# Hybrid decoder step: chunked recurrence, sparse attention, gated merge and feed-forward

A Trainium2 kernel in Tile, and a series of changes to it. Each change is traced through the code, then its result is given.

The kernel runs 512 prompt tokens and 64 sample tokens through a recurrent branch, an attention branch, a gated merge and a feed-forward block. Four head pairs go through `rw_chain`, which walks eight chunks with small matmuls and pulls projection work from generators between them; `TURNS` then interleaves attention heads, sample steps and compressed-key steps. TensorE multiplies operands split into a high and a low part, VectorE and ScalarE empty the PSUM banks, GpSimd does elementwise work in SBUF, and gates and projections wait in DRAM scratch. Tags in the pools `base`, `held`, `slots` and `psum` fix which tiles share a slot, and the `banks` table maps each use to a PSUM bank. The framework derives all semaphores from the tile accesses, and a few manual edges order work on one engine.

## The inputs

The reference program's inputs, by name, type and shape:

~~~text
x_prompt: float32 [1, 512, 1024]
x_sample: float32 [8, 8, 1024]
cache_cmp_kv: float32 [1, 20, 128, 2, 2, 64]
cache_slc_kv: float32 [1, 20, 128, 2, 2, 64]
cache_win_kv: float32 [1, 8, 256, 2, 2, 64]
state_rwkv: float32 [1, 8, 8, 64, 64]
state_rwkv_shift: float32 [1, 8, 1824]
page_table: int32 [8, 2]
g_mix: float32 [1, 1024]
w_in: float32 [1, 1024, 5176]
rwkv_mu: float32 [1, 1824]
rwkv_w0: float32 [1, 512]
rwkv_w_decay: float32 [1, 64, 512]
rwkv_a0: float32 [1, 512]
rwkv_w_aaa: float32 [1, 64, 512]
rwkv_w_gate: float32 [1, 160, 512]
rwkv_k_k: float32 [1, 512]
rwkv_k_a: float32 [1, 512]
rwkv_r_k: float32 [1, 8, 64]
rwkv_ln_w: float32 [1, 512]
rwkv_ln_b: float32 [1, 512]
nsa_pe_cmp: float32 [1, 2, 32, 64]
nsa_w_cmp1: float32 [1, 2, 32, 64, 128]
nsa_w_cmp2: float32 [1, 2, 128, 64]
w_br_rwkv: float32 [1, 512, 1024]
w_br_nsa: float32 [1, 512, 1024]
w_out: float32 [1, 1024, 1024]
g_ffn: float32 [1, 1024]
w_ffn_gate: float32 [1, 1024, 2816]
w_ffn_up: float32 [1, 1024, 2816]
w_ffn_down: float32 [1, 2816, 1024]
g_final: float32 [1024]
~~~

## The kernel

This version passes the check below. Parts that the changes do not touch are left out, as marked.

~~~python
import math
from contextlib import ExitStack
from itertools import cycle
from collections import deque
import numpy as np
import concourse.bass as bass
import concourse.tile as tile
from concourse import mybir
from concourse._compat import with_exitstack
F32 = mybir.dt.float32
F32R = mybir.dt.float32r
BF16 = mybir.dt.bfloat16
I32 = mybir.dt.int32
AF = mybir.ActivationFunctionType
ALU = mybir.AluOpType
AX = mybir.AxisListType
D = 1024
T = 512
DB = 8
DT = 8
TS = DB * DT
NTOK = T + TS
HALF = NTOK // 2
DFF = 2816
NFF = DFF // 128
NEGBIG = -1e30
KAPPA = 0.5 * math.exp(-0.5)
GN_EPS = 64e-5
EPS = 1e-6
C_R, C_WLO, C_K, C_V, C_ALO, C_GLO = 0, 512, 576, 1088, 1600, 1664
C_Q, C_KC, C_VC, C_KS, C_VS, C_KW, C_VW, C_GN = 1824, 2336, 2464, 2592, 2720, 2848, 2976, 3104
C_GR, C_GA = 3128, 4152
def shape_constants():
# ... lines 34 to 41 left out
    gp = np.tile(np.concatenate([strict, incl], 1), (2, 1))
    gs = np.tile(np.concatenate([strict * same, incl * same], 1), (2, 1))
# ... lines 44 to 47 left out
    pos = np.concatenate([np.arange(T), np.tile(256 + np.arange(DT), DB)]).astype(f)
# ... lines 49 to 80 left out
    bm = (np.arange(8)[None, :] == ((r % 64) // 8)[:, None]).astype(f)
    return {
        "k_mat": mat,
        "k_tab": tab,
        "k_cmp": cmp_p,
        "k_smn": smn,
        "k_smc": smc,
        "k_sel": sel.reshape(64, 512),
        "k_hb": np.concatenate([hsel, bm], 1).astype(f),
    }
FILL = (12, 0, 6, 2)
PULL = (3, 5, 3, 2)
TURNS = 'hhasAbsshsBShh3hssshshss'
@with_exitstack
def tile_hybrid_step(ctx: ExitStack, tc: tile.TileContext, I: dict, O: dict):
    nc = tc.nc
    MM = nc.tensor.matmul
    TR = nc.tensor.transpose
    V = nc.vector
    A = nc.scalar
    G = nc.gpsimd
    n_names = [0]
    scratch = ctx.enter_context(tc.tile_pool(name="scratch", bufs=1, space=bass.MemoryType.DRAM))
    def nm(s):
        n_names[0] += 1
        return f"{s}_{n_names[0]}"
    class Pool:
        def __init__(self, name, side="left", space=None):
            kw = {"space": space} if space else {"side": side}
            self.cm = tc.tile_pool(name=name, bufs=1, reuse_waits="tile", **kw)
            self.p = self.cm.__enter__()
        def close(self):
            self.cm.__exit__(None, None, None)
        def t(self, cols, name, tag=None, bufs=1, dt=F32):
            return self.p.tile([128, cols], dt, name=nm(name), tag=tag or name, bufs=bufs)
    psum = Pool("psum", space=bass.MemoryType.PSUM)
    banks = {t_: cycle(b) for t_, b in {
        "pd": (0, 1), "ps": (2, 3), "c0": (4, 5), "c1": (6, 7),
        "pS": (0, 1), "pT": (4, 5), "acc": (2,), "pc": (3,), "s0": (6,), "s1": (7,),
        "pdm": (3, 6, 7, 0, 1, 2), "pdf": (0, 1, 2, 3), "pss": (4, 5), "psf": (6, 7)}.items()}
    def PS(tag, name="ps"):
        return psum.p.tile([128, 512], F32, name=nm(name), tag=f"b{next(banks[tag])}", bufs=1)
    def f(ap):
        return ap.bitcast(F32)
    def dma(out, in_, eng=None):
        (eng or nc.sync).dma_start(out, in_)
    def tt(e, out, a, b, op):
        e.tensor_tensor(out, a, b, op)
    def bc(ap, shape):
        return ap.to_broadcast(shape)
    def half(a):
        return slice(a * HALF, (a + 1) * HALF)
    def cut(a):
        return slice(a * 256, 256 + a * 320)
    base = Pool("base")
    ident, vec, dvec, cst = base.t(128, "ident"), base.t(64, "vec"), base.t(16, "dvec"), base.t(4, "cst")
    ones_r = base.t(128, "ones_r", dt=F32R)
    npow = base.t(32, "npow")
    c_eps, c_ln = (cst[:, i:i + 1] for i in range(2))
    def C(cols=NTOK, name="c", dt=F32):
        return base.t(592, name, "c", 3, dt)[:, 0:cols]
    def tiny(name="tiny"):
        return base.t(48, name, "tiny", 8)
    mat, bones = base.t(256, "mat"), base.t(128, "bones", dt=F32R)
    gmask = (mat[:, 0:128], mat[:, 128:256])
    kcmp, khb = base.t(132, "kcmp"), base.t(16, "khb")
    ident_b, causal_b = base.t(128, "ident_b", dt=BF16), base.t(128, "causal_b", dt=BF16)
    gt = base.t(120, "gt")
    held = Pool("held")
    yr = [held.t(NTOK, "yr", "yr", 4) for _ in range(4)]
    slots = Pool("slots")
    def narrow(tag, name, cols=NTOK, dt=F32):
        p = held if tag in ("o4", "o5", "o6", "o7") else slots
        return p.t(NTOK, name, tag, 1, dt)[:, 0:cols]
    def wide(tag, name, cols=2 * NTOK, dt=F32):
        return slots.t(2 * NTOK, name, tag, 1, dt)[:, 0:cols]
    def block(tag, name, dt=F32):
        return slots.t(10 * NTOK, name, tag, 1, dt)
    hx = [(narrow(f"h{2 * k}", "hh", dt=F32R), narrow(f"h{2 * k + 1}", "hl", dt=F32R)) for k in range(8)]
    scanm, g0 = (narrow(n_, n_) for n_ in ("scanm", "g0"))
    lw, la, g1 = (narrow(n_, n_, dt=F32R) for n_ in ("tw", "la", "g1"))
    shT, so = base.t(15 * 8, "shT"), base.t(15 * 9, "so")
    xp, xsm = I["x_prompt"][0], I["x_sample"].rearrange("b t d -> (b t) d")
    def load_x(t_, j):
# ... lines 165 to 180 left out
    RP = [[(C_WLO, 0, 64), (C_ALO, 64, 64)], [(C_GLO, 0, 128)], [(C_GLO + 128, 0, 32)]]
# ... lines 182 to 207 left out
    def vc(i):
        return vec[:, i:i + 1]
    def rms_scale(st, n, width):
        V.tensor_scalar(st[0:n, 8:8 + width], st[0:n, 0:width], 1.0 / D, EPS, ALU.mult, ALU.add)
        tt(G, st[0:n, 16:16 + width], st[0:n, 8:8 + width], npow[0:n, 0:width], ALU.pow)
    ORDER = mybir.DependencyInfo(mybir.DependencyClass.NoSync, mybir.DependencyReason.DATA)
    def behind(i_, after):
        tc.add_manual_dep(i_.ins, after.ins.name, ORDER, reason="order of the engine's work")
# ... lines 216 to 266 left out
    def wload(fill):
        raw = base.t(1024, "wraw", "wraw", 2)
        fill(raw)
        return raw
    def wsplit(fill, n, hi_lo=None, raw=None, e=(A.copy, V)):
        raw = raw or wload(fill)
        hi, lo = hi_lo or (base.t(1024, "whi", "whi", 2, F32R), base.t(1024, "wlo", "wlo", 2, F32R))
        e[0](hi[:, 0:n], raw[:, 0:n])
        tt(e[1], lo[:, 0:n], raw[:, 0:n], f(hi[:, 0:n]), ALU.subtract)
        return hi, lo
    def wfill(src, pieces, kt=8):
        def fill(raw):
            r = raw[:, 0:kt * 128].rearrange("p (k c) -> p k c", c=128)
            for (c0, off, n) in pieces:
                dma(r[:, :, off:off + n], src[:, c0:c0 + n].rearrange("(k p) c -> p k c", p=128))
        return fill
    def wcols(src, pieces, kt=8, **kw):
        hi, lo = wsplit(wfill(src, pieces, kt), kt * 128, **kw)
        return [(hi[:, k * 128:k * 128 + 128], lo[:, k * 128:k * 128 + 128]) for k in range(kt)]
    anchor = [None]
    def mm3(pt, ws, xs, c, first=True, last=True):
        n, w_ = len(ws), c.stop - c.start
        for k in range(n):
            (wh, wl), (xh, xl) = ws[k], xs[k]
            for j, (w, x) in enumerate(((wh, xh), (wh, xl), (wl, xh))):
                i_ = MM(pt[:, 0:w_], lhsT=w, rhs=x[:, c], start=first and k == 0 and j == 0,
                        stop=last and k == n - 1 and j == 2)
                if j == 0 and anchor[0] is not None:
                    behind(i_, anchor[0])
    def dense(ws, xs, evac, tag="pd"):
        for a in range(2):
            pt = PS(tag, "pd")
            mm3(pt, ws, xs, half(a))
            evac(half(a), pt[:, 0:HALF])
    def split_act(src, hi, lo, scale=None, e=None):
        if scale is None:
            A.copy(hi, src)
            tt(e or V, lo, src, f(hi), ALU.subtract)
        else:
            A.mul(hi, src, scale)
            V.scalar_tensor_tensor(lo, src, scale, f(hi), ALU.mult, ALU.subtract)
    w_in, ahead, early = I["w_in"][0], {}, {}
    def proj(pieces, evac):
        ws = ahead.pop(pieces[0][0], None) or wcols(w_in, pieces, raw=early.pop(pieces[0][0], None))
        for a in range(2):
# ... lines 312 to 315 left out
            evac(cut(a), pt[:, 0:cut(a).stop - cut(a).start])
    def small_mm(terms, evac, tag="ps"):
        for a in range(2):
            pt = PS(tag, "sm")
            for i, (l, r) in enumerate(terms):
                MM(pt[:, 0:HALF], lhsT=l, rhs=r[:, half(a)], start=i == 0, stop=i == len(terms) - 1)
            evac(half(a), pt[:, 0:HALF])
# ... lines 323 to 343 left out
    def lora_gate(x, pe):
        A.activation(g0, x, AF.Tanh, scale=0.5)
        G.tensor_scalar(g0, g0, 0.5, 0.5, ALU.mult, ALU.add)
# ... lines 347 to 362 left out
    tiles, have = deque(), {}
    def pull(n):
        while n and tiles:
            if next(tiles[0], 1) is None:
                n -= 1
            else:
                tiles.popleft()
# ... lines 370 to 373 left out
    LORA_REST = [(C_GLO + 128, 0, 32), (C_GN, 32, 96)]
    def lora_tiles():
        xs = lambda: C(name="xs")
        for ti, (pieces, then) in enumerate(((RP[0], lora_decay), (RP[1], lora_gate),
                                             (LORA_REST, lora_rest))):
            tiles.append(shifted(pieces, ti, xs, then))
    def pair_tiles(i):
        for n_, b0, new in (("k", 7, lambda: narrow("o0", f"k{i}")), ("r", 3, lambda: narrow("o7", f"r{i}")),
                            ("v", 11, lambda: C(name="v"))):
            def then(x, pe, n_=n_):
                have[n_, i] = x
            tiles.append(shifted(RP[b0 + i], b0 + i, new, then))
    def chunks(ap):
        return ap.rearrange("p (c s) -> p c s", s=64)
    state, inv, bks = [], [], []
    def rw_tiles():
        state.extend(block(x, "state") for x in "XY")
        inv.extend(wide(x, x) for x in ("im", "iw"))
        bks.extend(wide(x, x) for x in ("bk0", "bk1"))
    def rw_state_tiles(i):
        t_ = state[i % 2]
        S = {"i": i, "par": i % 2, "ct": f"c{i % 2}"}
        w = 2 * NTOK
        S["ag"] = [t_[:, h * w:h * w + w].rearrange("p (c x) -> p c x", c=9) for h in range(2)]
        for k, n_ in ((2, "gb"), (3, "bt"), (4, "sv")):
            S[n_] = t_[:, k * w:k * w + w].rearrange("p (c h x) -> p c h x", c=9, h=2)
        S["lam"] = slots.t(32, "lam", "lam", 2).rearrange("p (h c) -> p h c", h=2)
        return S
    def rw_operands(S, i):
        cols = slice(i * 128, i * 128 + 128)
        k = need("k", i)
        kk, k2 = narrow("o1", "kk"), narrow("o2", "k2")
        A.activation(k2, k, AF.Square, scale=vc(V_KK + i))
        kh_, kl_ = narrow("o5", "k2h", dt=F32R), narrow("o6", "k2l", dt=F32R)
        split_act(k2, kh_, kl_)
        small_mm([(bones, kh_), (bones, kl_)], lambda c, ss: V.tensor_scalar(k2[:, c], ss, 1e-24, None, ALU.max))
        th, a = narrow("o3", "th"), narrow("o4", "a")
        raw, w = slots.t(128, "wr"), slots.t(384, "wl", "wg0", 1, F32R)
        for q, name in ((slice(0, 64), "rwkv_w_decay"), (slice(64, 128), "rwkv_w_aaa")):
            dma(raw[q], I[name][0][:, cols])
            c = slice(q.start * 2, q.start * 2 + 128)
            for q2 in (slice(0, 64), slice(64, 128)):
                behind(A.copy(w[q2, c], raw[q]), have["lora"])
            tt(V, w[q, 256:384], raw[q], f(w[q, c]), ALU.subtract)
        small_mm([(w[:, 0:128], lw), (w[0:64, 256:384], lw[0:64])],
                 lambda c, z: A.activation(th[:, c], z, AF.Tanh, bias=dvec[:, i:i + 1], scale=0.5))
        small_mm([(w[:, 128:256], la), (w[64:128, 256:384], la[64:128])],
                 lambda c, z: A.activation(a[:, c], z, AF.Tanh, bias=dvec[:, 4 + i:5 + i], scale=0.5))
        G.tensor_scalar(th, th, 1.0, None, ALU.add)
        cum, en = narrow("o5", "cum"), narrow("o6", "en")
        V.tensor_tensor_scan(cum, scanm, th, 0.0, ALU.mult, ALU.add)
        tt(G, th, cum, th, ALU.subtract)
# ... lines 426 to 439 left out
        V.scalar_tensor_tensor(k2, r, vc(V_RK + i), kh, ALU.mult, ALU.mult)
        bv = yr[i]
        small_mm([(f(bones), k2)], lambda c, pb: tt(V, bv[:, c], pb, v[:, c], ALU.mult))
        for c0 in (0, 4, 8):
            m = min(4, 9 - c0)
# ... lines 445 to 480 left out
    NU = 18
    def rw_inverse(S):
        d1 = scratch.tile([2, NU, 2, 16, 16], F32, name=nm(f"d1p{S['i']}"), tag="d1", bufs=2)
        d2 = scratch.tile([2, 2, NU, 2, 16, 16], F32, name=nm(f"d2p{S['i']}"), tag="d2", bufs=2)
# ... lines 485 to 510 left out
        for t_ in (S["b1"][64:128], S["wt"][64:96]):
            tc.add_manual_dep(G.memset(t_, 0.0).ins, S["scaled"].ins.name, ORDER, reason="behind the scalings")
# ... lines 513 to 569 left out
    def rw_fold_inverse(S):
        for h in range(2):
            for c0 in (0, 4, 8):
                m = min(4, 9 - c0)
                pw = PS(S["ct"])
                for c in range(m):
                    MM(pw[:, c * 64:c * 64 + 64], lhsT=S["at"][h][:, c0 + c], rhs=S["gb"][64:128, c0 + c, h], start=True, stop=True)
                A.copy(S["ag"][h][:, c0:c0 + m, 0:64], pw[:, 0:m * 64].rearrange("p (c s) -> p c s", s=64))
    def rw_state(S, i, h):
        s0 = slots.t(512, "s0n", f"zt{S['par']}")
        dma(s0[0:64].rearrange("p (b j) -> p b j", b=8), I["state_rwkv"][0][:, 2 * i + h].rearrange("b i j -> i b j"))
        pt = PS(S["ct"])
        for b in range(8):
            TR(pt[0:64, b * 64:b * 64 + 64], s0[0:64, b * 64:b * 64 + 64], ident[0:64, 0:64])
        s0t = slots.t(512, "s0t", f"s0{h}")
        A.copy(s0t[0:64], pt[0:64])
        return s0t
    def rw_samples(S, i):
        ag, gb, bt, sv, lam, par, ct = (S[x] for x in ("ag", "gb", "bt", "sv", "lam", "par", "ct"))
        G.memset(sv[0:64, 8], 0.0)
        yb = S["yb"].rearrange("p (j x) -> p j x", x=128)
        G.memset(yb[64:128, 4], 0.0)
        s0s = [rw_state(S, i, h) for h in range(2)]
        pq = PS(ct, "pq")
        pq4 = pq[:, 0:256].rearrange("p (h x b t) -> p h x b t", h=2, x=2, b=8)
        for h in range(2):
            rv = ag[h][0:64, 8].rearrange("p (x b t) -> p x b t", x=2, b=8)
            for b in range(8):
                MM(pq4[0:64, h, :, b], lhsT=s0s[h][0:64, b * 64:b * 64 + 64], rhs=rv[:, :, b], start=True, stop=True)
        sq = slots.t(512, "sq", f"zt{par}")
        A.copy(sq[0:64, 0:256], pq[0:64, 0:256])
        sos = []
        for h in range(2):
            s3 = s0s[h][0:64].rearrange("p (b i) -> p b i", b=8)
            tt(G, s3, s3, bc(lam[0:64, h, 8:16, None], [64, 8, 64]), ALU.mult)
            pt = PS(ct)
            for x in range(4):
                TR(pt[:, x * 64:x * 64 + 64], s0s[h][0:64, x * 128:x * 128 + 128], ident[0:64, 0:64])
            so_ = slots.t(512, "so", f"s0{h}")
            A.copy(so_[:, 0:256], pt[:, 0:256])
            sos.append(so_)
        qy = PS(ct, f"qy{i}c8")
        for h in range(2):
            o = qy[:, h * 64:h * 64 + 64]
            MM(o, lhsT=ag[h][:, 8], rhs=sv[:, 8, h], start=h == 0, stop=False, skip_group_check=True)
            MM(o, lhsT=sq[0:64, h * 128:h * 128 + 128], rhs=ident[0:64, 0:64], start=False, stop=True, skip_group_check=True)
        V.tensor_copy(sv[0:64, 8], qy[0:64, 0:128].rearrange("p (h i) -> p h i", i=64))
        for h in range(2):
            MM(qy[64:128, h * 64:h * 64 + 64], lhsT=gb[0:64, 8, h], rhs=sv[0:64, 8, h], start=False, stop=True,
               skip_group_check=True)
        A.copy(yb[0:64, 4], qy[64:128, 0:128])
        for h in range(2):
            ux = slots.t(512, "ux", f"zt{par}")
            tt(V, ux.rearrange("p (b i) -> p b i", b=8), bc(sv[:, 8, h][:, None, :], [128, 8, 64]),
               bc(khb[:, 8:16, None], [128, 8, 64]), ALU.mult)
            pn = PS(ct)
            for x in range(4):
                MM(pn[:, x * 64:x * 64 + 64], lhsT=ux[:, x * 128:x * 128 + 128], rhs=bt[:, 8, h], start=True, stop=True)
            so_ = sos[h]
            tt(V, so_[:, 0:256], so_[:, 0:256], pn[:, 0:256], ALU.add)
            for b in range(2):
                dma(O["s_rwkv"][0].rearrange("(x b) h i j -> b h i x j", b=2)[b, 2 * i + h],
                    so_[b * 64:b * 64 + 64, 0:256].rearrange("p (x j) -> p x j", x=4))
    def gate_weights(i, after):
        cols = slice(i * 128, i * 128 + 128)
        wg, w1 = slots.t(384, "wgate", "wg1"), slots.t(128, "w1", dt=F32R)
        dma(wg[:, 0:128], I["rwkv_w_gate"][0][0:128, cols])
        dma(wg[0:32, 128:256], I["rwkv_w_gate"][0][128:160, cols])
        for q in (slice(0, 32), slice(32, 64)):
            behind(A.copy(w1[q], wg[0:32, 128:256]), after)
        tt(V, w1[64:96], wg[0:32, 128:256], f(w1[0:32]), ALU.subtract)
        return wg, w1
    def rw_chain(S, i):
        ag, gb, bt, sv, lam = (S[x] for x in ("ag", "gb", "bt", "sv", "lam"))
        par, ct = S["par"], S["ct"]
        G.memset(sv[0:64, 0], 0.0)
        yb = S["yb"].rearrange("p (j x) -> p j x", x=128)
        cct = slots.t(640, "cct", f"cc{par}")
        ccs = cycle([cct[:, x * 128:x * 128 + 128] for x in range(5)])
        def cc(name):
            return next(ccs)
        def two(ap):
            return ap.rearrange("p (h i) -> p h i", i=64)
        for c in range(8):
            if c == 4:
                wg, w1 = gate_weights(i, out)
            qy = PS(ct, f"qy{i}c{c}")
            with tc.high_priority():
                for h in range(2):
                    i_ = MM(qy[:, h * 64:h * 64 + 64], lhsT=ag[h][:, c], rhs=sv[:, c, h], start=h == 0, stop=True, skip_group_check=True)
                sl = cc("sl")
                sl3 = two(sl[0:64])
                tt(G, sl3, sv[0:64, c], bc(lam[0:64, :, c:c + 1], [64, 2, 64]), ALU.mult)
                V.tensor_copy(sv[0:64, c], two(qy[0:64, 0:128]))
            anchor[0] = i_
            pull(PULL[i])
            with tc.high_priority():
                for h in range(2):
                    i_ = MM(qy[0:64, 128 + h * 64:192 + h * 64], lhsT=bt[:, c, h], rhs=sv[:, c, h], start=False, stop=True,
                            skip_group_check=True)
                pn = two(qy[0:64, 128:256])
                if c < 7:
                    tt(V, sv[0:64, c + 1], pn, sl3, ALU.add)
                else:
                    fin = cc(f"fin{i}")
                    tt(V, two(fin[0:64]), pn, sl3, ALU.add)
                for h in range(2):
                    MM(qy[64:128, h * 64:h * 64 + 64], lhsT=gb[0:64, c, h], rhs=sv[0:64, c, h], start=False, stop=True,
                       skip_group_check=True)
                out = A.copy(yb[(c % 2) * 64:(c % 2) * 64 + 64, c // 2], qy[64:128, 0:128])
            anchor[0] = i_
            pull(PULL[i])
        rw_samples(S, i)
        pf = PS(ct)
        TR(pf[:, 0:64], fin[0:64], ident[0:64, 0:64])
        fo = cc("fo")
        A.copy(fo[:, 0:64], pf[:, 0:64])
        dma(O["p_rwkv"][0, 0][2 * i:2 * i + 2].rearrange("h i j -> (h i) j"), fo[:, 0:64])
        st = slots.t(32, "gnst", "gnst", 2)
        y3 = yb.rearrange("p j (h i) -> p (j h) i", i=64)
        V.tensor_reduce(st[:, 0:10], y3, AX.X, ALU.add)
        V.tensor_scalar(st[:, 0:10], st[:, 0:10], -1.0 / 64, None, ALU.mult)
        tt(V, y3, y3, bc(st[:, 0:10, None], [128, 10, 64]), ALU.add)
        sq = slots.t(640, "gnsq", "ye")
        A.activation(sq.rearrange("p (j x) -> p j x", x=128), yb, AF.Square)
        V.tensor_reduce(st[:, 10:20], sq.rearrange("p (h i) -> p h i", i=64), AX.X, ALU.add)
        G.tensor_scalar(st[:, 10:20], st[:, 10:20], 1.0 / 64, GN_EPS, ALU.mult, ALU.add)
        tt(G, st[:, 20:30], st[:, 10:20], npow[:, 0:10], ALU.pow)
        tt(V, y3, y3, bc(st[:, 20:30, None], [128, 10, 64]), ALU.mult)
        p2, pt = PS(ct), PS(ct)
        TR(p2[:, 0:64], yb[0:64, 4], ident[0:64, 0:64])
        for j in range(4):
            TR(pt[:, j * 128:j * 128 + 128], yb[:, j], ident)
        y = slots.t(640, f"yT{i}", "ye")[:, 0:NTOK]
        A.activation(y[:, 0:T], pt, AF.Identity, bias=vc(V_LNB + i), scale=vc(V_LNW + i))
        A.activation(y[:, T:NTOK], p2[:, 0:64], AF.Identity, bias=vc(V_LNB + i), scale=vc(V_LNW + i))
        tt(G, y, y, yr[i], ALU.add)
        small_mm([(wg[:, 0:128], g0), (w1[0:96], g1[0:96])],
                 lambda c, pg: tt(V, yr[i][:, c], y[:, c], pg, ALU.mult), ct)
    def shift_out():
        for (t0, n) in ((0, 8), (8, 7)):
            pt = PS("pc")
            m = n * 9
            TR(pt[0:m, 0:128], so[:, t0 * 9:t0 * 9 + m], ident)
            st = C(128, name="sho")
            A.copy(st[0:m], pt[0:m, 0:128])
            for ti in range(t0, t0 + n):
                for (c0, off, w) in RP[ti]:
                    r0 = (ti - t0) * 9
                    dma(O["p_shift"][0, :, c0:c0 + w], st[r0:r0 + 1, off:off + w])
                    dma(O["s_shift"][0, :, c0:c0 + w], st[r0 + 1:r0 + 9, off:off + w])
    N = {}
    SHUF = list(range(8, 16)) + list(range(8)) + list(range(16, 32))
    def rope(raw, out, tmp):
        V.stream_shuffle(tmp, raw, SHUF)
        tt(V, tmp, tmp, N["sin"], ALU.mult)
        tt(G, out, raw, N["cos"], ALU.mult)
        tt(V, out, out, tmp, ALU.add)
    nsp = scratch.tile([10, 128, NTOK], F32, name="nsp", tag="nsp", bufs=1)
    NS = [[(C_KS, 0, 128)], [(C_VS, 0, 128)], [(C_KW, 0, 128)], [(C_VW, 0, 128)], [(C_KC, 0, 128)], [(C_VC, 0, 128)]]
    NS += [[(C_Q + i * 64, 0, 64), (C_Q + (i + 4) * 64, 64, 64)] for i in range(4)]
    def project(j):
        def evac(cs, pt):
            t_ = half_tile("nsp", cs)
            A.mul(t_, pt, 0.125) if j > 5 else A.copy(t_, pt)
            dma(nsp[j][:, cs], t_)
        return proj(NS[j], evac)
    def projected(j, t_):
        dma(t_, nsp[j])
        return t_
    def to_tokens(x, main, last, name, j):
# ... lines 741 to 752 left out
        else:
            dma(o.rearrange("b t k c -> (b t) k c")[:, j], last[0:64])
    def half_tile(name, cols):
        return base.t(320, name, "ge", 2)[:, 0:cols.stop - cols.start]
    def key_stack(kr, g, kh, kl):
# ... lines 758 to 784 left out
    ZW = 164
    def page_ids():
        pt_i = base.p.tile([1, 16], I32, name="ptab", tag="ptab", bufs=1)
        dma(pt_i, I["page_table"].rearrange("(o b) p -> o (b p)", o=1))
        N["ptab"] = pt_i
    def page_index(i):
        return nc.sync.value_load(N["ptab"][0:1, i:i + 1], min_val=0, max_val=I["cache_cmp_kv"].shape[1] - 1)
# ... lines 792 to 818 left out
    def cmp_build(c):
        zt_ = block("Y", "z", F32R)
        zh, zl = (zt_[:, x * 16 * ZW:(x + 1) * 16 * ZW].rearrange("p (l g n) -> p l g n", l=8, g=2) for x in range(2))
        for z in (zh, zl):
            G.memset(f(z[:, :, :, 162:164]), 0.0)
        def put(pt, n0):
            src = pt.rearrange("p (g n l) -> p g n l", g=2, l=8)
            oh, ol = (z[:, :, :, n0:n0 + 32].rearrange("p l g n -> p g n l") for z in (zh, zl))
            A.copy(oh, src)
            tt(V, ol, src, f(oh), ALU.subtract)
        pt = PS("pc")
        for g in range(2):
            for x in range(2):
                MM(pt[x * 64:x * 64 + 64, g * 256:g * 256 + 256], lhsT=ident[:, g * 64:g * 64 + 64],
                   rhs=N["craw"][c][:, x:T:2], start=True, stop=True)
        put(pt, 0)
        for k in range(4):
            pt = PS("pc")
            for j in range(2):
                pages = N["cp"][2 * k + j][:, 0:512].rearrange("p (k g c) -> p k g c", k=2, g=2)
                for g in range(2):
                    TR(pt[:, (g * 2 + j) * 128:(g * 2 + j) * 128 + 128], pages[:, c, g], ident)
            put(pt, 32 + 32 * k)
        pv_ = N["pe"][c][:, 0:16].rearrange("p (x l) -> p l x", x=2)
        for g in range(2):
            A.copy(zh[:, :, g, 160:162], pv_)
            tt(V, zl[:, :, g, 160:162], pv_, f(zh[:, :, g, 160:162]), ALU.subtract)
        N["z", c] = zh, zl
    def cmp_hidden(c):
        zh, zl = N["z", c]
        ph = PS("pc")
        po = ph[:, 0:324].rearrange("p (g n) -> p g n", g=2)
        w1 = I["nsa_w_cmp1"][0, c].rearrange("(k two) d h -> (two d) k h", two=2)
        for hf in range(2):
            def fill(raw, hf=hf):
                dma(raw.rearrange("p (k c) -> p k c", c=128), w1[:, hf * 8:hf * 8 + 8])
            wh, wl = wsplit(fill, 1024)
            for l in range(8):
                sl_ = slice(l * 128, l * 128 + 128)
                for j, (w, z) in enumerate(((wh, zh), (wh, zl), (wl, zh))):
                    MM(po, lhsT=w[:, sl_], rhs=z[:, l, :, hf:hf + 162], start=hf == 0 and l == 0 and j == 0,
                       stop=hf == 1 and l == 7 and j == 2)
        bias = tiny("cb")
        V.tensor_copy(bias[:, 0:1], po[:, 0, 160:161])
        V.tensor_scalar(bias[:, 1:2], bias[:, 0:1], 0.5, None, ALU.mult)
        th = slots.t(640, "cth", "ye")
        th, hb = (th[:, x * 320:x * 320 + 320].rearrange("p (g n) -> p g n", g=2) for x in range(2))
        A.activation(th, po[:, :, 0:160], AF.Tanh, bias=bias[:, 1:2], scale=0.5)
        V.tensor_scalar(hb, po[:, :, 0:160], bias[:, 0:1], None, ALU.add)
        V.scalar_tensor_tensor(hb, th, 1.0, hb, ALU.add, ALU.mult)
        ho = hb
        w2 = N["w2"][c]
        if c == 0:
            kbd, kcs = base.t(64, "kbd"), base.t(128, "kcs")
            pk = PS("pc")
            for g in range(2):
                MM(pk[g * 64:g * 64 + 64, 0:160], lhsT=w2, rhs=ho[:, g, 0:160], start=True, stop=True)
            G.memset(kbd, 0.0)
            for g in range(2):
                q = slice(g * 64, g * 64 + 64)
                A.mul(kbd[q, g * 32:g * 32 + 32], pk[q, 0:32], 0.5)
            A.mul(kcs, pk[:, 32:160], 0.5)
            N["kbd"], N["kcs"] = kbd, kcs
        else:
            vcs = base.t(128, "vcs")
            pv3 = PS("pc")
            for g in range(2):
                MM(pv3[:, g * 64:g * 64 + 64], lhsT=ho[:, g, 32:160], rhs=w2, start=True, stop=True)
            A.mul(vcs, pv3[:, 0:128], 0.5)
            pv2 = PS("pc")
            for j in range(4):
                MM(pv2[j * 32:j * 32 + 32, 0:64], lhsT=ho[:, j % 2, 0:32], rhs=w2, start=True, stop=True)
            vcc = slots.t(640, "vcc", "ye", 1, F32R)[:, 0:256]
            G.memset(f(vcc), 0.0)
            for j in range(4):
                q, g = slice(j * 32, j * 32 + 32), j % 2 * 64
                vh, vl = vcc[q, g:g + 64], vcc[q, 128 + g:192 + g]
                A.mul(vh, pv2[q, 0:64], 0.5)
                V.scalar_tensor_tensor(vl, pv2[q, 0:64], 0.5, f(vh), ALU.mult, ALU.subtract)
            N["vcc"], N["vcs"] = vcc, vcs
# ... lines 899 to 974 left out
    def ns_head(h):
        g, i = h // 4, h % 4
        own, other = slice(g * 64, g * 64 + 64), slice(64 - g * 64, 128 - g * 64)
        qr = N["qr"][i]
        qs = slots.t(640, "qst", next(qs_tags), 1, F32R)[:, 0:T]
        A.copy(qs[own], qr[own, 0:T])
        tt(V, qs[other], qr[own, 0:T], f(qs[own]), ALU.subtract)
        po = PS("acc", "acc")
        for bi, name in ((1, "slc"), (2, "win")):
            br = N[name]
            kh, kl = br["kst"][g]
            for hf in range(2):
                ptx = [next_pt() for _ in range(hf + 1)]
                pth, ptl = ([t_[x] for t_ in ptx] for x in range(2))
                for q in range(2):
                    qt = hf * 2 + q
                    nk = (qt + 1) * 128
                    pS = PS("pS", "pS")
                    MM(pS[:, 0:nk], lhsT=qs[:, qt * 128:qt * 128 + 128], rhs=kh[:, 0:nk], start=True, stop=False,
                       skip_group_check=True)
                    MM(pS[:, 0:nk], lhsT=qs[:, qt * 128:qt * 128 + 128], rhs=kl[:, 0:nk], start=False, stop=False,
                       skip_group_check=True)
                    MM(pS[:, qt * 128:nk], lhsT=ident_b, rhs=causal_b, start=False, stop=True, skip_group_check=True)
                    st = next(N["ast"])
                    V.tensor_reduce(st[:, 0:1], pS[:, 0:nk], AX.X, ALU.max, negate=True)
                    tag, w = next(P_tags)
                    P = slots.t(w, "P", tag)
                    A.activation(P[:, 0:nk], pS[:, 0:nk], AF.Exp, bias=st[:, 0:1], accum_out=st[:, 1:2])
                    V.reciprocal(st[:, 2:3], st[:, 1:2])
                    G.tensor_scalar(P[:, 0:nk], P[:, 0:nk], st[:, 2:3], gv[:, qt, h * 3 + bi:h * 3 + bi + 1],
                                    ALU.mult, ALU.mult)
                    pT = PS("pT", "pT")
                    for kt in range(qt + 1):
                        TR(pT[:, kt * 128:kt * 128 + 128], P[:, kt * 128:kt * 128 + 128], ident)
                    for m in range(hf + 1):
                        n = min(2, qt + 1 - 2 * m)
                        if n <= 0:
                            continue
                        src = pT[:, m * 256:m * 256 + n * 128].rearrange("p (k q) -> p k q", k=n)
                        oh = pth[m].rearrange("p (k q) -> p k q", k=2)[:, 0:n, q * 128:q * 128 + 128]
                        ol = ptl[m].rearrange("p (k q) -> p k q", k=2)[:, 0:n, q * 128:q * 128 + 128]
                        split_act(src, oh, ol)
                for kt in range(2 * hf + 2):
                    m, kk = kt // 2, kt % 2
                    q0 = 128 if kt == 2 * hf + 1 else 0
                    c0 = hf * 256 + q0
                    lv = br["vcat"][:, kt, g].rearrange("p x d -> p (x d)")
                    for j, ptx in enumerate((pth, ptl)):
                        MM(po[:, c0:hf * 256 + 256], lhsT=lv, rhs=ptx[m][:, kk * 256 + q0:kk * 256 + 256],
                           start=name == "slc" and hf == 0 and kt == 0 and j == 0,
                           stop=name == "win" and hf == 1 and kt == 3 and j == 1, skip_group_check=True)
        A.copy(qr[own, 0:T], po[64:128])
        tt(V, qr[own, 0:T], qr[own, 0:T], po[0:64], ALU.add)
    def ns_compressed(i):
        po = PS("pS", "acc")
        q, p_ = slice(64 * (i % 2), 64 * (i % 2) + 64), N["pct"][i // 2]
        for j, (x, y) in enumerate(((0, 0), (0, 1), (1, 0))):
            MM(po, lhsT=N["vcc"][q, x * 128:x * 128 + 128], rhs=p_[y][q], start=j == 0, stop=j == 2)
        tt(V, N["qr"][i][:, 0:T], N["qr"][i][:, 0:T], po, ALU.add)
# ... lines 1034 to 1036 left out
    def ns_sample():
# ... lines 1038 to 1049 left out
        def softmax(pS, n, q, b):
# ... lines 1051 to 1053 left out
            P = slots.t(w, "sP", tag)[:, 0:n]
# ... lines 1055 to 1064 left out
        for bi, name in ((1, "slc"), (2, "win")):
            br = N[name]
            for q in range(4):
# ... lines 1068 to 1095 left out
                P = softmax(pS[:, 0:320], 320, q, bi)
# ... lines 1097 to 1101 left out
                PT = slots.t(384, "sPT", next(sPT_tags))[:, 0:384]
# ... lines 1103 to 1117 left out
        for q in range(4):
            ps = PS(f"s{q % 2}", "pSs")
            pS, pT, po, yq = ps[:, 0:128], ps[:, 128:256], ps[:, 256:384], ya[:, q * 128:q * 128 + 128]
            MM(pS, lhsT=N["qbu"][:, q * 128:q * 128 + 128], rhs=N["kcs"], start=True, stop=False)
            MM(pS, lhsT=ident_b, rhs=smb["k_smc"][:, q * 128:q * 128 + 128], start=False, stop=True)
            P = softmax(pS, 128, q, 0)
            TR(pT, P, ident)
            PT = slots.t(384, "sPT", next(sPT_tags))[:, 0:128]
            A.copy(PT, pT)
            MM(po, lhsT=N["vcs"], rhs=PT, start=True, stop=True)
            tt(V, yq, yq, po, ALU.add)
            yield
        for i in range(4):
            for g in range(2):
                q = slice(g * 64, g * 64 + 64)
                yv = ya[q].rearrange("p (b g t h) -> p b g t h", b=8, g=2, t=8)[:, :, g, :, i]
                G.tensor_scalar(N["yf"][i][q, T:NTOK].rearrange("p (b t) -> p b t", t=8), yv, 1.0, None, ALU.mult)
    gsp = scratch.tile([16, 128, NTOK], F32, name="gsp", tag="gsp", bufs=1)
    def gate(c):
        def evac(cs, pt):
            t_ = half_tile("gate", cs)
            A.activation(t_, pt, AF.Tanh, scale=0.5)
            dma(gsp[c][:, cs], t_)
        return proj([((C_GR if c < 8 else C_GA) + (c % 8) * 128, 0, 128)], evac)
    def br_weights(src, c2, permuted):
        def fill(raw):
            r = raw.rearrange("p (k c) -> p k c", c=256)
            cols = slice(c2 * 256, c2 * 256 + 256)
            if permuted:
                v = src.rearrange("(g i d) c -> g d i c", g=2, i=4)
                for g in range(2):
                    dma(r[g * 64:g * 64 + 64], v[g][:, :, cols])
            else:
                dma(r, src[:, cols].rearrange("(k p) c -> p k c", p=128))
        hi, lo = wsplit(fill, 1024)
        return [[(hi[:, k * 256 + x * 128:k * 256 + x * 128 + 128], lo[:, k * 256 + x * 128:k * 256 + x * 128 + 128])
                 for k in range(4)] for x in range(2)]
    def merge_all(mp):
        sp = []
        for ys in (yr, N["yf"]):
            sp.append([tuple(mp.t(NTOK, n_, "ysp", 16, F32R) for n_ in ("yh", "yl")) for _ in range(4)])
            for y, hi_lo in zip(ys, sp[-1]):
                if ys is yr:
                    with tc.high_priority():
                        split_act(y, *hi_lo)
                else:
                    split_act(y, *hi_lo)
        out = []
        for c2 in range(4):
            ts_ = {}
            for k, (src, permuted) in enumerate(((I["w_br_rwkv"][0], False), (I["w_br_nsa"][0], True))):
                ws = br_weights(src, c2, permuted)
                for x in range(2):
                    t_ = mp.t(NTOK, "gt", "gtile", 4)
                    dma(t_, gsp[k * 8 + c2 * 2 + x])
                    dense(ws[x], sp[k], lambda cs, pt, t_=t_: V.scalar_tensor_tensor(t_[:, cs], t_[:, cs], 1.0, pt, ALU.add, ALU.mult), "pdm")
                    ts_[k, x] = t_
            for x in range(2):
                tt(G, ts_[0, x], ts_[0, x], ts_[1, x], ALU.add)
                mh, ml = mp.t(NTOK, "mh", "m", 16, F32R), mp.t(NTOK, "ml", "m", 16, F32R)
                split_act(ts_[0, x], mh, ml, 0.5)
                out.append((mh, ml))
        return out
    def residual(xpool, x2p):
        xt2 = [load_x(xpool.t(1024, "xt", "xt", 5), j) for j in range(5)]
        x2 = []
        for k in range(8):
            pt, p2 = PS("pss"), PS("pss")
            for j in range(4):
                TR(pt[:, j * 128:(j + 1) * 128], xt2[j][:, k * 128:(k + 1) * 128], ident)
# ... lines 1188 to 1190 left out
            A.copy(t_[:, T:NTOK], p2[:, 0:64])
            x2.append(t_)
        return x2
    def out_proj(mrg, x2, x2p):
        h2, rs = [], x2p.t(NTOK, "rs2")
        for c in range(8):
            def evac(cs, pt, c=c):
                tt(V, x2[c][:, cs], x2[c][:, cs], pt, ALU.add)
            dense(wcols(I["w_out"][0], [(c * 128, 0, 128)]), mrg, evac, "pdf")
            sq = C(name="xsq") if c else rs
            A.activation(sq, x2[c], AF.Square)
            if c:
                tt(G if c < 7 else V, rs, rs, sq, ALU.add)
            hh, hl = x2p.t(NTOK, "h2h", "h2", 16, F32R), x2p.t(NTOK, "h2l", "h2", 16, F32R)
            split_act(x2[c], hh, hl, vc(8 + c))
            h2.append((hh, hl))
        sh, sl = C(NTOK, "sqh", F32R), C(NTOK, "sql", F32R)
        split_act(rs, sh, sl)
        pss = [PS("pss", "pss") for _ in range(2)]
        for a in range(2):
            for j, s_ in enumerate((sh, sl)):
# ... lines 1212 to 1215 left out
        return h2, rs
    def ffn(fp, h2, rs, x2):
        act = []
        for j in range(NFF):
            sg = C(name="sg")
            def ev_gate(cs, pt, sg=sg):
                tt(V, sg[:, cs], pt, rs[:, cs], ALU.mult)
                A.activation(sg[:, cs], sg[:, cs], AF.Silu)
            dense(wcols(I["w_ffn_gate"][0], [(j * 128, 0, 128)]), h2, ev_gate, "pdf")
            up = C(name="up")
            def ev_up(cs, pt, sg=sg, up=up):
                tt(V, up[:, cs], pt, rs[:, cs], ALU.mult)
            dense(wcols(I["w_ffn_up"][0], [(j * 128, 0, 128)]), h2, ev_up, "pdf")
# ... lines 1229 to 1233 left out
    def down_finish(fp, act, x2):
# ... lines 1235 to 1237 left out
        cuts = ((0, 8), (8, 8), (16, NFF - 16))
        def weights(c, k0, n, hi_lo=None):
            return wcols(I["w_ffn_down"][0][k0 * 128:(k0 + n) * 128], [(c * 128, 0, 128)], n, hi_lo=hi_lo)
        def tokens(c, groups):
# ... lines 1242 to 1295 left out
    def spares(n):
        tiles.extend(g_ for _, g_ in zip(range(n), spare))
    def ops(i):
        S = rw_state_tiles(i)
# ... lines 1300 to 1311 left out
    def fold(i):
        with tc.high_priority():
            rw_merge_inverse(S_of[i])
            rw_fold_inverse(S_of[i])
    fold(0)
    for i in range(4):
# ... lines 1318 to 1320 left out
        if i == 3:
            ns_operands()
        pull(16 * FILL[i])
        rw_chain(S_of[i], i)
        if i < 3:
            fold(i + 1)
        if i < 2:
            S_of.append(ops(i + 2))
    pull(1000)
    ns_cmp_start()
    ns_operands_rest()
    N["yf"] = N["qr"]
    heads = iter(range(8))
    smp = ns_sample()
    def samples(n):
        for _ in range(n):
            next(smp, None)
    def ring_one():
        N["pt"].append(tuple(slots.t(640, "pt", f"{x}1", 1, F32R)[:, 0:512] for x in ("cc", "yb")))
    def ring_more():
        t_ = N["pct_"]
        N["pt"] += [(t_[:, x * 1024:x * 1024 + 512], t_[:, x * 1024 + 512:x * 1024 + 1024]) for x in (2, 3, 4)]
    step = {"h": lambda: ns_head(next(heads)), "s": lambda: samples(1), "a": lambda: cmp_build(0), "A": lambda: cmp_hidden(0),
            "b": lambda: cmp_build(1), "B": lambda: cmp_hidden(1), "S": ns_cmp_softmax,
            "1": ring_one, "3": ring_more}
    for x in TURNS:
        step[x]()
    shift_out()
    samples(100)
    for i in range(4):
        ns_compressed(i)
    slots.close()
    x2p = Pool("x2", "right")
    mp = Pool("m", "right")
    xpool = Pool("xt")
    x2 = residual(xpool, x2p)
    mrg = merge_all(mp)
    xpool.close()
    held.close()
    h2p = Pool("h2")
    h2, rs = out_proj(mrg, x2, h2p)
    mp.close()
    fp = Pool("ffn", "right")
    act = ffn(fp, h2, rs, x2)
    h2p.close()
    fin = Pool("fin")
# ... lines 1367 to 1372 left out
_OUT = [
# ... lines 1374 to 1379 left out
def kernel(**inputs):
    import concourse.bacc as bacc
    from concourse.bass_utils import run_bass_kernel_spmd
    nc = bacc.Bacc("TRN2", target_bir_lowering=False, num_devices=1)
    arrays, ins, outs = {}, {}, {}
    named = {k: np.ascontiguousarray(v) for k, v in inputs.items()}
    named.update(shape_constants())
    for name, a in named.items():
        key = f"in_{name}"
        arrays[key] = a
        ins[name] = nc.dram_tensor(key, a.shape, mybir.dt.from_np(a.dtype), kind="ExternalInput").ap()
    for name, shape in _OUT:
        outs[name] = nc.dram_tensor(f"out_{name}", shape, F32, kind="ExternalOutput").ap()
# ... lines 1393 to 1396 left out
TCK = dict(schedule_with_timeline_sim=True)
~~~

## The check

Each version is built for the chip and then run in the instruction-level simulator with its race detector on. The run must end, and the outputs must be finite and agree with the reference within bounds. A version can fail by a data race (a PSUM bank conflict among them), a semaphore race, a deadlock, NaN or inf, wrong values, a read of memory that it has not written, or a refusal by the build. The simulator fills memory that was never written with NaN and refuses most reads of bytes that still belong to an earlier tile. Tile gives a tile its slot at its first write; tiles of one tag take their slots in the order in which the code first writes them, while other ready work may be reordered; a deadlock over slots is found when the kernel is built.

## Change 1, to the kernel above

This one passes the check and is taken as given; a later change starts from it.

~~~diff
--- before.py
+++ after.py
@@ -117,7 +117,7 @@
     banks = {t_: cycle(b) for t_, b in {
         "pd": (0, 1), "ps": (2, 3), "c0": (4, 5), "c1": (6, 7),
         "pS": (0, 1), "pT": (4, 5), "acc": (2,), "pc": (3,), "s0": (6,), "s1": (7,),
-        "pdm": (3, 6, 7, 0, 1, 2), "pdf": (0, 1, 2, 3), "pss": (4, 5), "psf": (6, 7)}.items()}
+        "pdm": (3, 6, 7, 0, 1, 2), "pdr": (3,), "pdf": (0, 1, 2, 3), "pss": (4, 5), "psf": (6, 7)}.items()}
     def PS(tag, name="ps"):
         return psum.p.tile([128, 512], F32, name=nm(name), tag=f"b{next(banks[tag])}", bufs=1)
     def f(ap):
~~~

## Change 2, to the kernel above

~~~diff
--- before.py
+++ after.py
@@ -673,10 +673,9 @@
                 else:
                     fin = cc(f"fin{i}")
                     tt(V, two(fin[0:64]), pn, sl3, ALU.add)
-                for h in range(2):
-                    MM(qy[64:128, h * 64:h * 64 + 64], lhsT=gb[0:64, c, h], rhs=sv[0:64, c, h], start=False, stop=True,
-                       skip_group_check=True)
-                out = A.copy(yb[(c % 2) * 64:(c % 2) * 64 + 64, c // 2], qy[64:128, 0:128])
+                yo = yb[(c % 2) * 64:(c % 2) * 64 + 64, c // 2]
+                out = A.copy(yo, qy[64:128, 0:128])
+                tt(V, yo, qy[64:128, 128:256], yo, ALU.add)
             anchor[0] = i_
             pull(PULL[i])
         rw_samples(S, i)
@@ -704,7 +703,7 @@
         A.activation(y[:, 0:T], pt, AF.Identity, bias=vc(V_LNB + i), scale=vc(V_LNW + i))
         A.activation(y[:, T:NTOK], p2[:, 0:64], AF.Identity, bias=vc(V_LNB + i), scale=vc(V_LNW + i))
         tt(G, y, y, yr[i], ALU.add)
-        small_mm([(wg[:, 0:128], g0), (w1[0:96], g1[0:96])],
+        small_mm([(wg[:, 0:128], g0), (w1, g1)],
                  lambda c, pg: tt(V, yr[i][:, c], y[:, c], pg, ALU.mult), ct)
     def shift_out():
         for (t0, n) in ((0, 8), (8, 7)):
~~~

The `gb` matmuls in `rw_chain` give way to a vector add of `qy[64:128, 128:256]`, and the gate product takes all 128 partitions of `w1` and `g1`. Two things are to be checked: whether `qy[64:128, 128:256]` holds the term that the removed matmuls supplied when it is read, and whether partitions 96 to 127 of `w1` and `g1` are written before `small_mm` reads them.

`ag[h][:, c]` is 128 columns wide, so the first two matmuls of a chunk write `qy[:, 0:128]` on all 128 partitions. `bt[:, c, h]` is 64 wide, and its matmuls write `qy[0:64, 128 + h * 64:192 + h * 64]`, which is partitions 0 to 63 only. No matmul writes `qy[64:128, 128:256]`. The `gb` product that used to be added into `qy[64:128, 0:128]` is gone and nothing produces it elsewhere.

For pair 0, `ct` is `"c0"`, banks 4 and 5, which earlier `PS` tiles such as `pw` of `rw_fold_inverse` have used. Those bytes of `qy` still belong to an earlier tile. The first chunk, `c = 0`, reaches `tt(V, yo, qy[64:128, 128:256], yo, ALU.add)`, and the simulator refuses the read. A chip would add stale data.

`gate_weights` writes `w1[0:32]`, `w1[32:64]` and `w1[64:96]`, and no printed line writes partitions 96 to 127, which `(w1, g1)` now reads. This second fault comes later, because that `small_mm` follows all eight chunks, `rw_samples` and the normalisation.

Verdict: it reads memory that it has not written, or goes out of bounds.

Result: the version read memory that it had not written, or went out of bounds.

~~~text
RuntimeError: Attempt to read data for psum tensor qy0c0_341_2380 (id: 137) accessed memory that's potentially conflicting with
  - ps_254_1621 (line 122, id: 111)
~~~

## Change 3, to the kernel above

~~~diff
--- before.py
+++ after.py
@@ -632,7 +632,7 @@
                     so_[b * 64:b * 64 + 64, 0:256].rearrange("p (x j) -> p x j", x=4))
     def gate_weights(i, after):
         cols = slice(i * 128, i * 128 + 128)
-        wg, w1 = slots.t(384, "wgate", "wg1"), slots.t(128, "w1", dt=F32R)
+        wg, w1 = slots.t(256, "wgate", "wg1"), slots.t(128, "w1", dt=F32R)
         dma(wg[:, 0:128], I["rwkv_w_gate"][0][0:128, cols])
         dma(wg[0:32, 128:256], I["rwkv_w_gate"][0][128:160, cols])
         for q in (slice(0, 32), slice(32, 64)):
~~~

The `wgate` tile in `gate_weights` shrinks from 384 to 256 columns under tag `wg1`. Two things are to be checked: whether every access to `wg`, in `gate_weights` and in the final `small_mm` of `rw_chain`, stays within columns 0 to 255, and whether any other tile of tag `wg1` still gets a slot large enough for its own columns.

`wg` is touched in five ways. One DMA writes `wg[:, 0:128]` and a second writes `wg[0:32, 128:256]`. The two `A.copy(w1[q], wg[0:32, 128:256])` and the subtraction into `w1[64:96]` read that second block. At the end of `rw_chain`, `small_mm` takes `wg[:, 0:128]` as its stationary operand. The highest column in any of these is 255, so columns 256 to 383 had neither a writer nor a reader, and 256 columns, 1024 bytes per partition, hold all the data. Partitions 32 to 127 of columns 128 to 255 stay unwritten, and every read of those columns names `wg[0:32]`.

A tag's slot is as large as the widest tile requested under it. A narrower `wgate` therefore cannot shrink the slot below what another tile of `wg1` asks for; it only stops asking for 384 itself. The order is untouched as well: the first DMA of the next pair's `wgate` waits for the previous pair's closing `small_mm`, which is coded earlier. The matmul reads the same weights.

Verdict: it passes the check.

Result: the version passed the check.

## Change 4, on top of change 1

This one passes the check and is taken as given; later changes start from it.

~~~diff
--- before.py
+++ after.py
@@ -90,7 +90,7 @@
     }
 FILL = (12, 0, 6, 2)
 PULL = (3, 5, 3, 2)
-TURNS = 'hhasAbsshsBShh3hssshshss'
+TURNS = 'haAbBSyhsshs3hmsshsmhsshmshsmss'
 @with_exitstack
 def tile_hybrid_step(ctx: ExitStack, tc: tile.TileContext, I: dict, O: dict):
     nc = tc.nc
@@ -1152,26 +1152,38 @@
         hi, lo = wsplit(fill, 1024)
         return [[(hi[:, k * 256 + x * 128:k * 256 + x * 128 + 128], lo[:, k * 256 + x * 128:k * 256 + x * 128 + 128])
                  for k in range(4)] for x in range(2)]
+    def split_recurrent():
+        out = []
+        for y, tags in zip(yr, (("h0", "h1"), ("h2", "h3"), ("h8", "h9"), ("o3", "yr"))):
+            hi, lo = (held.t(NTOK, "ys", x, 4, F32R) if x == "yr" else narrow(x, "ys", dt=F32R) for x in tags)
+            split_act(y, hi, lo)
+            out.append((hi, lo))
+        return out
+    def merge_recurrent(c2, sp):
+        ws = br_weights(I["w_br_rwkv"][0], c2, False)
+        for x in range(2):
+            for a in range(2):
+                rows = gsp[c2 * 2 + x][:, half(a)]
+                t_ = half_tile("gm", half(a))
+                dma(t_, rows)
+                pt = PS("pdr", "pd")
+                mm3(pt, ws[x], sp, half(a))
+                V.scalar_tensor_tensor(t_, t_, 1.0, pt[:, 0:HALF], ALU.add, ALU.mult)
+                dma(rows, t_)
     def merge_all(mp):
-        sp = []
-        for ys in (yr, N["yf"]):
-            sp.append([tuple(mp.t(NTOK, n_, "ysp", 16, F32R) for n_ in ("yh", "yl")) for _ in range(4)])
-            for y, hi_lo in zip(ys, sp[-1]):
-                if ys is yr:
-                    with tc.high_priority():
-                        split_act(y, *hi_lo)
-                else:
-                    split_act(y, *hi_lo)
+        sp = [tuple(mp.t(NTOK, n_, "ysp", 8, F32R) for n_ in ("yh", "yl")) for _ in range(4)]
+        for y, hi_lo in zip(N["yf"], sp):
+            split_act(y, *hi_lo)
         out = []
         for c2 in range(4):
             ts_ = {}
-            for k, (src, permuted) in enumerate(((I["w_br_rwkv"][0], False), (I["w_br_nsa"][0], True))):
-                ws = br_weights(src, c2, permuted)
-                for x in range(2):
-                    t_ = mp.t(NTOK, "gt", "gtile", 4)
-                    dma(t_, gsp[k * 8 + c2 * 2 + x])
-                    dense(ws[x], sp[k], lambda cs, pt, t_=t_: V.scalar_tensor_tensor(t_[:, cs], t_[:, cs], 1.0, pt, ALU.add, ALU.mult), "pdm")
-                    ts_[k, x] = t_
+            ws = br_weights(I["w_br_nsa"][0], c2, True)
+            for x in range(2):
+                for k in range(2):
+                    ts_[k, x] = mp.t(NTOK, "gt", "gtile", 4)
+                    dma(ts_[k, x], gsp[k * 8 + c2 * 2 + x])
+                t_ = ts_[1, x]
+                dense(ws[x], sp, lambda cs, pt, t_=t_: V.scalar_tensor_tensor(t_[:, cs], t_[:, cs], 1.0, pt, ALU.add, ALU.mult), "pdm")
             for x in range(2):
                 tt(G, ts_[0, x], ts_[0, x], ts_[1, x], ALU.add)
                 mh, ml = mp.t(NTOK, "mh", "m", 16, F32R), mp.t(NTOK, "ml", "m", 16, F32R)
@@ -1342,11 +1354,14 @@
         N["pt"] += [(t_[:, x * 1024:x * 1024 + 512], t_[:, x * 1024 + 512:x * 1024 + 1024]) for x in (2, 3, 4)]
     step = {"h": lambda: ns_head(next(heads)), "s": lambda: samples(1), "a": lambda: cmp_build(0), "A": lambda: cmp_hidden(0),
             "b": lambda: cmp_build(1), "B": lambda: cmp_hidden(1), "S": ns_cmp_softmax,
-            "1": ring_one, "3": ring_more}
+            "1": ring_one, "3": ring_more, "y": lambda: sp_r.extend(split_recurrent()), "m": lambda: merge_recurrent(next(pairs), sp_r)}
+    pairs = iter(range(4))
+    anchor[0] = None
+    sp_r = []
     for x in TURNS:
         step[x]()
+    samples(100)
     shift_out()
-    samples(100)
     for i in range(4):
         ns_compressed(i)
     slots.close()
~~~

## Change 5, on top of change 4

~~~diff
--- before.py
+++ after.py
@@ -90,7 +90,8 @@
     }
 FILL = (12, 0, 6, 2)
 PULL = (3, 5, 3, 2)
-TURNS = 'haAbBSyhsshs3hmsshsmhsshmshsmss'
+MERGE = 3
+TURNS = 'hhasAbsshsBShh3hssshshss'
 @with_exitstack
 def tile_hybrid_step(ctx: ExitStack, tc: tile.TileContext, I: dict, O: dict):
     nc = tc.nc
@@ -581,7 +582,7 @@
         pt = PS(S["ct"])
         for b in range(8):
             TR(pt[0:64, b * 64:b * 64 + 64], s0[0:64, b * 64:b * 64 + 64], ident[0:64, 0:64])
-        s0t = slots.t(512, "s0t", f"s0{h}")
+        s0t = slots.t(NTOK, "s0t", f"s0{h}")[:, 0:512]
         A.copy(s0t[0:64], pt[0:64])
         return s0t
     def rw_samples(S, i):
@@ -605,7 +606,7 @@
             pt = PS(ct)
             for x in range(4):
                 TR(pt[:, x * 64:x * 64 + 64], s0s[h][0:64, x * 128:x * 128 + 128], ident[0:64, 0:64])
-            so_ = slots.t(512, "so", f"s0{h}")
+            so_ = slots.t(NTOK, "so", f"s0{h}")[:, 0:512]
             A.copy(so_[:, 0:256], pt[:, 0:256])
             sos.append(so_)
         qy = PS(ct, f"qy{i}c8")
@@ -1154,7 +1155,7 @@
                  for k in range(4)] for x in range(2)]
     def split_recurrent():
         out = []
-        for y, tags in zip(yr, (("h0", "h1"), ("h2", "h3"), ("h8", "h9"), ("o3", "yr"))):
+        for y, tags in zip(yr, (("g0", "g1"), ("s00", "yr"), ("s01", "yr"), ("yr", "o3"))):
             hi, lo = (held.t(NTOK, "ys", x, 4, F32R) if x == "yr" else narrow(x, "ys", dt=F32R) for x in tags)
             split_act(y, hi, lo)
             out.append((hi, lo))
~~~

`TURNS` gets the older step string back, a constant `MERGE` is added, the `s0{h}` tiles widen to `NTOK`, and `split_recurrent` takes other tags. Two things are to be checked: whether the fifth to seventh tiles of tag `yr` replace only entries of `yr` that are already split, and whether `merge_recurrent` runs for all four `c2` before `merge_all` reads `gsp`.

The fifth to seventh `yr` tiles would come from `split_recurrent`, where each of them follows the split of an earlier entry in code order. Its only caller is the lambda under `"y"` in `step`. The string `'hhasAbsshsBShh3hssshshss'` holds no `y`, so none of these tiles is allocated and `sp_r` stays empty.

`merge_recurrent` is called only by the lambda under `"m"`, and the string holds no `m` either: it runs zero times where four are needed, and `MERGE` is read by nobody. Rows 0 to 7 of `gsp` keep what `gate` stored, the `Tanh` of half the gate. `merge_all` loads them into `ts_[0, x]`, applies `dense` to `ts_[1, x]` alone, and adds the two.

The recurrent share of the sum is thus the bare gate value in place of one plus the gate times the projected `yr`; no printed line that runs after `rw_chain` reads `yr` into the merge. All bytes are written and finite, but `out_proj` and `ffn` carry the wrong sum into the prompt and sample activations. The recurrent states leave by DMA in `rw_chain` and are untouched.

Verdict: it gives wrong values.

Result: the version gave wrong values.

~~~text
output 0 (1, 512, 1024): relative error 1.262e+00 (under 2e-2 is asked for); farthest at (0, 142, 57): 28.761173248291016 for -25.50462532043457
output 1 (8, 8, 1024): relative error 1.231e+00 (under 2e-2 is asked for); farthest at (6, 0, 588): 30.15652847290039 for -14.513007164001465
output 2 (1, 1, 512, 2, 2, 64): relative error 4.865e-07 (under 2e-2 is asked for); farthest at (0, 0, 367, 0, 0, 63): 4.344980239868164 for 4.34497594833374
output 3 (1, 1, 512, 2, 2, 64): relative error 4.859e-07 (under 2e-2 is asked for); farthest at (0, 0, 315, 1, 1, 38): -2.8918886184692383 for -2.8918848037719727
output 4 (1, 1, 512, 2, 2, 64): relative error 4.860e-07 (under 2e-2 is asked for); farthest at (0, 0, 500, 0, 0, 43): -1.432371735572815 for -1.4323759078979492
[cut]
~~~
